# A change to a kernel

A Trainium2 kernel in Tile. Each change is traced through the code before it is run; then its result is given, and at the end why.

## The inputs

From the reference program:

~~~python
D_MODEL = 1024
BATCH = 1
SEQ = 512
DEPTH = 1
MLA_HEADS = 8
MLA_Q_RANK = 384
MLA_KV_RANK = 256
MLA_NOPE_DIM = 64
MLA_ROPE_DIM = 32
MLA_V_DIM = 64
MLA_QK_DIM = MLA_NOPE_DIM + MLA_ROPE_DIM
FOX_HEADS = 8
FOX_HEAD_DIM = 64
FOX_WIDTH = FOX_HEADS * FOX_HEAD_DIM
MIX_WIDTH = MLA_HEADS * MLA_V_DIM + FOX_WIDTH
ROPE_THETA = 10000.0
BLOCK_Q = 128
IN_SPLITS = (MLA_Q_RANK, MLA_KV_RANK, MLA_ROPE_DIM, FOX_WIDTH, FOX_WIDTH, FOX_WIDTH, FOX_HEADS)
IN_WIDTH = sum(IN_SPLITS)
PEER_HEADS = 8
N_KEYS = 128
N_EXPERTS = N_KEYS * N_KEYS
PEER_QDIM = 256
PEER_HALF = PEER_QDIM // 2
PEER_TOPK = 16
PEER_CHUNK = 64
EPS = 1e-6
kernel_name = "hybrid_mla_fox_peer_adaln_layer"
_drawn_inputs = setup_inputs
def setup_inputs(seed: int = 0) -> dict:
    key = jax.random.key(seed)
    ks = jax.random.split(key, 24)
    f32 = jnp.float32
    D = D_MODEL
    def nrm(k, shape, scale):
        return jax.random.normal(k, shape, f32) * scale
    def gain(k, n):
        return 1.0 + 0.02 * jax.random.normal(k, (n,), f32)
    x = jax.random.normal(ks[0], (BATCH, SEQ, D), f32)
    c = jax.random.normal(ks[1], (BATCH, D), f32)
    offset = jax.random.randint(ks[2], (BATCH, 1), 0, 1024, dtype=jnp.int32)
    positions = (offset + jnp.arange(SEQ, dtype=jnp.int32)[None, :]).astype(jnp.int32)
    return {
        "x": x,
        "c": c,
        "positions": positions,
        "w_ada": nrm(ks[3], (D, 6 * D), 0.5 * D ** -0.5),
        "b_ada": nrm(ks[4], (6 * D,), 0.01),
        "norm1_g": gain(ks[5], D),
        "w_in": nrm(ks[6], (D, IN_WIDTH), D ** -0.5),
        "mla_qa_g": gain(ks[7], MLA_Q_RANK),
        "mla_kva_g": gain(ks[8], MLA_KV_RANK),
        "w_uq": nrm(ks[9], (MLA_Q_RANK, MLA_HEADS * MLA_QK_DIM), MLA_Q_RANK ** -0.5),
        "w_ukv": nrm(ks[10], (MLA_KV_RANK, MLA_HEADS * (MLA_NOPE_DIM + MLA_V_DIM)), MLA_KV_RANK ** -0.5),
        "mla_q_g": gain(ks[11], MLA_QK_DIM),
        "mla_k_g": gain(ks[12], MLA_QK_DIM),
        "fox_q_g": gain(ks[13], FOX_HEAD_DIM),
        "fox_k_g": gain(ks[14], FOX_HEAD_DIM),
        "b_f": 2.0 + 0.5 * jax.random.normal(ks[15], (FOX_HEADS,), f32),
        "w_o": nrm(ks[16], (MIX_WIDTH, D), MIX_WIDTH ** -0.5),
        "norm2_g": gain(ks[17], D),
        "w_pq": nrm(ks[18], (D, PEER_HEADS * PEER_QDIM), D ** -0.5),
        "sub_keys": nrm(ks[19], (PEER_HEADS, 2, N_KEYS, PEER_HALF), PEER_HALF ** -0.5),
        "peer_u": nrm(ks[20], (N_EXPERTS, D), D ** -0.5),
        "peer_v": nrm(ks[21], (N_EXPERTS, D), PEER_HEADS ** -0.5),
    }
def setup_inputs(seed=0):
    import zlib
    import numpy as np
    out = dict(_drawn_inputs(seed))
    spreads = {}
    factors = {'b_ada': 5.929,
     'norm1_g': 8.0,
     'mla_qa_g': 8.0,
     'mla_kva_g': 8.0,
     'mla_q_g': 8.0,
     'mla_k_g': 8.0,
     'fox_q_g': 8.0,
     'fox_k_g': 8.0,
     'b_f': 4.512,
     'norm2_g': 6.703}
    for name, (base, spread) in spreads.items():
        noise = np.random.default_rng([zlib.crc32(name.encode()), seed]).standard_normal(out[name].shape)
        drawn = base * np.exp(spread * noise) if base else spread * noise
        out[name] = __import__('jax').numpy.asarray(drawn.astype(out[name].dtype))
    for name, factor in factors.items():
        out[name] = (out[name] * factor).astype(out[name].dtype)
    return out
~~~

## The kernel

This version passes the check below. Parts that the changes do not touch are left out, as marked.

~~~python
import math
from contextlib import ExitStack
import numpy as np
import concourse.bass as bass
import concourse.bacc as bacc
import concourse.tile as tile
from concourse import mybir
from concourse.bass_utils import run_bass_kernel_spmd
F32 = mybir.dt.float32
F32R = mybir.dt.float32r
F16 = mybir.dt.float16
I32 = mybir.dt.int32
U16 = mybir.dt.uint16
AF = mybir.ActivationFunctionType
OP = mybir.AluOpType
AX = mybir.AxisListType
PSUM = bass.MemoryType.PSUM
P = 128
S = 512
D = 1024
KD = D // P
NT = S // P
H = 8
QR, KVR, ND, RD, VD = 384, 256, 64, 32, 64
# ... lines 25 to 27 left out
NK = 128
TOPK = 16
NE = NK * NK
PAIRS = [(a, b) for a in range(TOPK) for b in range(TOPK) if (a + 1) * (b + 1) <= TOPK]
# ... lines 32 to 45 stand in the diff
        nb = TOPK // (a + 1)
        a2 = a
        while a2 < TOPK and TOPK // (a2 + 1) == nb:
            a2 += 1
        runs.append((col, a, a2 - a, nb))
        col += (a2 - a) * nb
        a = a2
    return runs
class Layer:
    def __init__(self, ctx, tc, I, out):
# ... lines 56 to 63 stand in the diff
        self.dr = pool("dr", 1, space=bass.MemoryType.DRAM)
    def bank(self, shape=(P, 512), name="bank"):
        return self.ps.tile(list(shape), F32, name=name, tag="bank")
    def k4(self, shape, name, dt=F32):
        return self.k4p.tile(list(shape), dt, name=name, tag="k4")
    def k3(self, shape, name, dt=F32):
        return self.k3p.tile(list(shape), dt, name=name, tag="k3")
    def sm(self, shape, name, dt=F32, bufs=None):
        return self.wk.tile(list(shape), dt, name=name, tag=name, **({"bufs": bufs} if bufs else {}))
    def rsqrt(self, out, ss, n, inv, tag):
        v = self.nc.vector
        nx, y, t = (self.sm([P, n], x + tag) for x in ("nx", "ry", "rt"))
        v.tensor_scalar(nx, ss, inv, EPS, op0=OP.mult, op1=OP.add)
# ... lines 77 to 82 left out
    def transposes(self, srcs, evac, rows=P):
        for j0 in range(0, len(srcs), 4):
            n = min(4, len(srcs) - j0)
            pb = self.bank()
            for j in range(n):
                self.nc.tensor.transpose(pb[:rows, j * P:(j + 1) * P], srcs[j0 + j], self.ident)
            evac(j0, n, pb[:rows, :n * P].rearrange("p (n t) -> p n t", n=n))
    def ecopy(self, dst, src, i=0):
# ... lines 91 to 97 left out
        def f(j, n, p):
            for q in range(n):
                d, s, x = dst[:, j + q, :], p[:, q, :], j + q
                if x % 2:
                    if b is None:
                        self.nc.vector.tensor_scalar(d, s, a[:, x:x + 1], None, op0=OP.mult)
                    else:
                        self.nc.vector.tensor_scalar(d, s, a[:, x:x + 1], b[:, x:x + 1], op0=OP.mult, op1=OP.add)
                else:
                    self.nc.scalar.activation(d, s, AF.Identity, scale=a[:, x:x + 1],
                                              bias=0.0 if b is None else b[:, x:x + 1])
        return f
    def mm(self, pb, lhs, rhs, kd):
        for k in range(kd):
            self.nc.tensor.matmul(pb, lhs(k), rhs(k), start=(k == 0), stop=(k == kd - 1))
    def setup(self):
        nc, cp, I = self.nc, self.cp, self.I
# ... lines 115 to 134 left out
        self.io16 = cp.tile([P, NK, OT], F16, name="io16")
# ... lines 136 to 153 left out
    def rope_tables(self):
        nc, cp, I = self.nc, self.cp, self.I
# ... lines 156 to 174 left out
        for _ in range(3):
# ... lines 176 to 183 left out
        for src, dst in ((r, sn), (rc, cs)):
            v.tensor_scalar(src, src, -top, top, op0=OP.max, op1=OP.min)
            nc.scalar.activation(dst, src, AF.Sin)
        sn, cs = (t.rearrange("p (a b) -> p a b", a=NT) for t in (sn, cs))
        self.rope = {}
        for j, name in enumerate("qk"):
            g1 = rg[:, j * RD:j * RD + hf][:, None, :].to_broadcast([P, NT, hf])
            g2 = rg[:, j * RD + hf:(j + 1) * RD][:, None, :].to_broadcast([P, NT, hf])
            c = cp.tile([P, NT, RD], F32, name="rc_" + name)
            s = cp.tile([P, NT, RD], F32, name="rs_" + name)
            v.tensor_tensor(out=c[:, :, :hf], in0=cs, in1=g1, op=OP.mult)
            v.tensor_tensor(out=c[:, :, hf:], in0=cs, in1=g2, op=OP.mult)
            v.scalar_tensor_tensor(out=s[:, :, :hf], in0=sn, scalar=-1.0, in1=g2, op0=OP.mult, op1=OP.mult)
            v.tensor_tensor(out=s[:, :, hf:], in0=sn, in1=g1, op=OP.mult)
            self.rope[name] = (c, s)
    def wload(self, src):
        w = self.w16.tile(list(src.shape), F32, name="w", tag="w")
        self.nc.sync.dma_start(w, src)
        return w
    def mod_sums(self, j, half):
        v = self.nc.vector
        w = self.wload(self.I["w_ada"][j, half])
        acc = self.k3([P, 512], "macc")
        v.tensor_scalar(acc, w[:, 0], self.csb[:, 0:1], None, op0=OP.mult)
        for k in range(1, KD):
            v.scalar_tensor_tensor(out=acc, in0=w[:, k], scalar=self.csb[:, k:k + 1], in1=acc, op0=OP.mult, op1=OP.add)
        return acc
    def mod_cols(self, j, name, bias, gain=None):
        nc = self.nc
        t = self.cp.tile([P, KD], F32, name=name)
        pb = self.bank()
        for half in range(2):
            acc = self.mod_sums(j, half)
            for q in range(4):
                c = half * 4 + q
                nc.tensor.matmul(pb[:, c:c + 1], acc[:, q * P:(q + 1) * P], self.ones[:, 0:1], start=True, stop=True)
        nc.vector.tensor_tensor(out=t, in0=pb[:, :KD], in1=self.cols[:, bias * KD:(bias + 1) * KD], op=OP.add)
        if gain is not None:
            nc.vector.scalar_tensor_tensor(out=t, in0=t, scalar=1.0, in1=self.cols[:, gain * KD:(gain + 1) * KD],
                                           op0=OP.add, op1=OP.mult)
        return t
    def mod_row(self, j, name, row):
        nc = self.nc
        t = self.k4([P, D], name)
        b = self.k4([P, D], name + "b")
        nc.sync.dma_start(b, self.I["rows"][row:row + 1, :].to_broadcast([P, D]))
        for half in range(2):
            c = slice(half * 512, (half + 1) * 512)
            acc = self.mod_sums(j, half)
            pb = self.bank()
            nc.tensor.matmul(pb, self.ones, acc, start=True, stop=True)
            nc.vector.tensor_tensor(out=t[:, c], in0=pb, in1=b[:, c], op=OP.add)
        return t
    def normed_T(self, dst, x, a, b):
        nc = self.nc
        h = self.k4([P, D], "xn")
        ss, rstd = self.sm([P, 1], "nss"), self.sm([P, 1], "nrs")
        nc.scalar.activation(h, x, AF.Square, accum_out=ss)
        self.rsqrt(rstd, ss, 1, 1.0 / D, "n")
        nc.vector.tensor_scalar(h, x, rstd, None, op0=OP.mult)
        self.transposes([h[:, k * P:(k + 1) * P] for k in range(KD)], self.scaled(dst, a, b))
    def latents(self, group, T):
        nc, I = self.nc, self.I
        v = nc.vector
        n1 = KVR + RD + H
        w0, w1 = self.wload(I["w_c0"]), self.wload(I["w_c1"])
        for i in group:
            hT = T[i]["hT"]
            pq, pk = self.bank(), self.bank()
            self.mm(pq[:, :QR], lambda k: hT[:, k, :], lambda k: w0[:, k, :], KD)
            self.mm(pk[:, :n1], lambda k: hT[:, k, :], lambda k: w1[:, k, :], KD)
            cl = self.k3([P, QR + KVR], "cl")
            kf = self.sm([P, RD + H], "kf", bufs=NT)
            ss, rs = self.sm([P, 3], "ssl", bufs=NT), self.sm([P, 2], "rsl")
            nc.scalar.activation(cl[:, :QR], pq[:, :QR], AF.Square, accum_out=ss[:, 0:1], scale=QR ** -0.5)
            nc.scalar.activation(cl[:, QR:], pk[:, :KVR], AF.Square, accum_out=ss[:, 1:2], scale=KVR ** -0.5)
            nc.scalar.activation(cl[:, :RD], pk[:, KVR:KVR + RD], AF.Square, accum_out=ss[:, 2:3])
            self.rsqrt(rs, ss[:, :2], 2, 1.0, "l")
            v.tensor_scalar(cl[:, :QR], pq[:, :QR], rs[:, 0:1], None, op0=OP.mult)
            v.tensor_scalar(cl[:, QR:], pk[:, :KVR], rs[:, 1:2], None, op0=OP.mult)
            v.tensor_copy(kf, pk[:, KVR:n1])
# ... lines 265 to 270 stand in the diff
        z, e, s2, pl = (self.sm([P, H], x) for x in ("fz", "fe", "fs", "fp"))
        v.tensor_tensor(out=z, in0=T["fl"], in1=self.bf, op=OP.add)
# ... lines 273 to 284 left out
        pb = self.bank()
        for j in range(i + 1):
            nc.tensor.matmul(pb[:, :H], self.tri if j == i else self.ones, self.logf[j],
                             start=(j == 0), stop=(j == i))
        T["fcum"] = self.sm([P, H], "fcum", bufs=NT)
        v.tensor_copy(T["fcum"], pb[:, :H])
    def mla_qkv(self, group, T):
        I = self.I
# ... lines 293 to 298 stand in the diff
        lT = T["lT"]
        HQ = H // 2
        pq = [self.bank() for _ in range(2)]
        for a in range(2):
            self.mm(pq[a][:, :HQ * QK], lambda k: lT[:, k, :], lambda k: wuq[:, k, a * HQ * QK:(a + 1) * HQ * QK], 3)
        pk, pv = self.bank(), self.bank()
        self.mm(pk, lambda k: lT[:, 3 + k, :], lambda k: wkv[:, k, :H * ND], 2)
        self.mm(pv, lambda k: lT[:, 3 + k, :], lambda k: wkv[:, k, H * ND:], 2)
        T["V"] = self.k4([P, 2, H, VD], "V")
        nc.scalar.copy(T["V"][:, 0].rearrange("p h d -> p (h d)"), pv)
        k3 = pk.rearrange("p (h d) -> p h d", h=H)
        q3 = [p[:, :HQ * QK].rearrange("p (h d) -> p h d", h=HQ) for p in pq]
        ss, rs = self.sm([P, 2, H], "ssa"), self.sm([P, 2, H], "rsa")
        qa, ka = self.k3([P, H, QK], "qa"), self.k3([P, H, QK], "ka")
        for a in range(2):
            nc.scalar.activation(qa[:, a * HQ:(a + 1) * HQ], q3[a], AF.Square)
        nc.scalar.activation(ka[:, :, :ND], k3, AF.Square)
# ... lines 316 to 319 left out
        for a in range(2):
            hs = slice(a * HQ, (a + 1) * HQ)
# ... lines 322 to 324 left out
        bc = lambda t, n: t[:, None, :].to_broadcast([P, H, n])
# ... lines 326 to 343 left out
    def head_transposes(self, dst, src, rows, gain):
# ... lines 345 to 349 left out
        self.transposes([src[:, h, :] for h in range(H)], ev, rows)
    def fox_qkv(self, group, T):
        nc, I = self.nc, self.I
        v = nc.vector
        for j, n in enumerate(("w_fk", "w_fq")):
            w = self.wload(I[n])
            for i in group:
                pb = self.bank()
                self.mm(pb, lambda k: T[i]["hT"][:, k, :], lambda k: w[:, k, :], KD)
                p3 = pb.rearrange("p (h d) -> p h d", h=H)
                f = self.k3([P, H, FD + 2], "f")
                ss, rs = self.sm([P, H], "ssb"), self.sm([P, H], "rsb")
                nc.scalar.activation(f[:, :, :FD], p3, AF.Square)
                v.tensor_reduce(out=ss, in_=f[:, :, :FD], axis=AX.X, op=OP.add)
                self.rsqrt(rs, ss, H, 1.0 / FD, "h")
                v.tensor_tensor(out=f[:, :, :FD], in0=p3, in1=rs[:, :, None].to_broadcast([P, H, FD]), op=OP.mult)
                nc.gpsimd.memset(f[:, :, FD + j:FD + 1 + j], 1.0)
                nc.gpsimd.tensor_copy(f[:, :, FD + 1 - j], T[i]["fcum"])
# ... lines 368 to 378 stand in the diff
        n = (i + 1) * P
# ... lines 380 to 386 stand in the diff
            for j in range(i + 1):
                nc.tensor.matmul(ps[:, j * P:(j + 1) * P], T[i][Q][:, h, :], T[j][K][:, h, :], start=True, stop=True)
            s = self.k3([P, S], "s")
            v.tensor_tensor_reduce(out=s[:, :n], in0=ps[:, :n], in1=self.mask[:, S - n:], op0=OP.add, op1=OP.min,
                                   scale=1.0, scalar=3e38, accum_out=mn[:, h:h + 1])
# ... lines 392 to 404 stand in the diff
        nc = self.nc
        for i in group:
            self.x[i] = self.k4([P, D], "x1")
            nc.sync.dma_start(self.x[i], self.I["x"][i * P:(i + 1) * P, :])
        for half in range(2):
            w = self.wload(self.I["w_o"][half])
            cs = slice(half * 512, (half + 1) * 512)
            for i in group:
                pb = self.bank()
                self.mm(pb, lambda k: T[i]["oT"][:, k, :], lambda k: w[:, k, :], KD)
# ... lines 415 to 426 stand in the diff
            ti = self.sm([P, len(group), 4, 2, TOPK], "ti", U16, bufs=4)
            for c in (2 * hh, 2 * hh + 1):
                w = self.wload(self.I["w_pq"][c])
                keys = self.k3([P, 4, NK], "keys")
                nc.sync.dma_start(keys, self.I["keys"][c])
                qT = self.k4([P, 4, n], "qpT")
                for j in range(4):
                    pb = self.bank()
                    self.mm(pb[:, :n], lambda k: w[:, k, j * P:(j + 1) * P], lambda k: hT[k // 4][:, k % 4, :], KD)
                    self.ecopy(qT[:, j, :], pb[:, :n], j)
                for a in range(len(group)):
                    pb = self.bank()
                    for j in range(4):
                        nc.tensor.matmul(pb[:, j * NK:(j + 1) * NK], qT[:, j, a * P:(a + 1) * P], keys[:, j, :],
                                         start=True, stop=True)
                    sc = self.k3([P, 4, NK], "sc")
                    nc.scalar.copy(sc.rearrange("p a b -> p (a b)"), pb)
                    for j in range(4):
# ... lines 445 to 459 stand in the diff
        self.normed_T(full, self.x[i], a2, b2)
        for q in range(2):
            nc.gpsimd.tensor_copy(hT[q][:, :, a * P:(a + 1) * P], full[:, q * 4:(q + 1) * 4, :])
        if i == SPARSE:
            self.h2 = self.k4([P, KD, P], "h2")
            self.transposes([full[:, k, :] for k in range(KD)], self.into(self.h2))
        else:
            t = DENSE.index(i) * P
            for q in range(4):
                hi, lo = self.hhi[q][:, :, t:t + P], self.hlo[q][:, :, t:t + P]
                nc.scalar.copy(hi, full[:, 2 * q:2 * q + 2, :])
                nc.gpsimd.tensor_tensor(out=lo, in0=full[:, 2 * q:2 * q + 2, :], in1=hi, op=OP.subtract)
    def top16(self, src, scratch, vals, idx):
        v = self.nc.vector
        v.max(out=vals[:, :8], in_=src)
        v.max_index(out=idx[:, :8], in_max=vals[:, :8], in_values=src)
        v.match_replace(out=scratch, in_to_replace=vals[:, :8], in_values=src, imm_value=-3e38)
        v.max(out=vals[:, 8:], in_=scratch)
        v.max_index(out=idx[:, 8:], in_max=vals[:, 8:], in_values=scratch)
    def select(self, tv, ti, ids, gate, hh, ng):
        nc = self.nc
        v = nc.vector
        R = ng * 4
        t1 = self.sm([P, R, 2, TOPK], "tif", bufs=1)
        v.tensor_copy(t1.rearrange("p r z k -> p (r z k)"), ti.rearrange("p a h z k -> p (a h z k)"))
        v.tensor_scalar(t1[:, :, 0, :], t1[:, :, 0, :], float(NK), None, op0=OP.mult)
        cand, cid = self.sm([P, R, NP], "cand", bufs=1), self.sm([P, R, NP], "cid", bufs=1)
        tv = tv.rearrange("p a h z k -> p (a h) z k")
        for col, a, na, nb in pair_runs():
            for src, dst in ((tv, cand), (t1, cid)):
                for q in range(1 if nb == 1 else na):
                    n = na if nb == 1 else nb
                    i0 = src[:, :, 0, a:a + n] if nb == 1 else src[:, :, 0, a + q:a + q + 1].to_broadcast([P, R, n])
                    i1 = src[:, :, 1, 0:1].to_broadcast([P, R, n]) if nb == 1 else src[:, :, 1, :n]
                    c0 = col + q * n
                    v.tensor_tensor(out=dst[:, :, c0:c0 + n], in0=i0, in1=i1, op=OP.add)
        ts, tp = self.sm([P, R, TOPK], "ts"), self.sm([P, R, TOPK], "tp", U16)
        tpf, idf = self.sm([P, R, TOPK], "tpf", bufs=1), self.sm([P, R, TOPK], "idf", bufs=1)
        c2 = self.sm([P, NP], "c2")
        for r in range(R):
            self.top16(cand[:, r], c2, ts[:, r], tp[:, r])
        v.tensor_copy(tpf, tp)
        for r in range(R):
# ... lines 503 to 508 stand in the diff
        v.tensor_tensor(out=tg, in0=ts, in1=ts[:, :, 0:1].to_broadcast([P, R, TOPK]), op=OP.subtract)
        nc.scalar.activation(tg, tg, AF.Exp)
        v.tensor_reduce(out=gs, in_=tg, axis=AX.X, op=OP.add)
        v.reciprocal(gs, gs)
        for a in range(ng):
            v.tensor_tensor(out=gate[:, a, 4 * hh:4 * hh + 4, :], in0=tg[:, 4 * a:4 * a + 4, :],
                            in1=gs[:, 4 * a:4 * a + 4][:, :, None].to_broadcast([P, 4, TOPK]), op=OP.mult)
    def gate_matrix(self, i, ids, gate):
        nc = self.nc
        v = nc.vector
        e = self.k3([P, 3, P], "e")
        ei = self.sm([P, 2, P], "ei", I32, bufs=1)
        v.tensor_scalar(ei[:, 0], ids, 7, None, op0=OP.logical_shift_right)
        v.tensor_scalar(ei[:, 1], ids, NK - 1, None, op0=OP.bitwise_and)
        v.tensor_copy(e[:, :2], ei)
        nc.scalar.activation(e[:, 2], gate, AF.Copy, scale=GSCALE)
        eT = self.k3([P, 3, P], "eT")
        pb = self.bank()
        for q in range(3):
            nc.tensor.transpose(pb[:, q * P:(q + 1) * P], e[:, q], self.ident)
        v.tensor_copy(eT.rearrange("p a b -> p (a b)"), pb[:, :3 * P])
        t0 = DENSE.index(i) * P
        e16 = self.sm([P, 4, P], "e16", F16, bufs=1)
        v.tensor_copy(e16[:, :3], eT[:, :3])
        v.tensor_tensor(out=e16[:, 3], in0=eT[:, 2], in1=e16[:, 2], op=OP.subtract)
        g16 = lambda t: t.rearrange("p (j t) -> p j t", t=OT)
# ... lines 535 to 554 stand in the diff
        t = self.k4([P, D], "gat")
        self.nc.gpsimd.indirect_dma_start(out=t, out_offset=None, in_=self.I[table],
                                          in_offset=bass.IndirectOffsetOnAxis(ap=ids[:, k:k + 1], axis=0))
        return t
    def sparse_steps(self, ids, gate):
        nc = self.nc
        v = nc.vector
        n = H * TOPK
        a = self.cp.tile([P, n], F32, name="sact")
        w = self.cp.tile([P, n], F32, name="swgt")
        self.y = self.k4([P, D], "y")
        scr = self.k4([P, D], "scr")
        h2 = self.h2.rearrange("p k t -> p (k t)")
        for b in range(0, n + TOPK, TOPK):
            for q in range(TOPK):
                if b < n:
                    k = b + q
                    u = self.gather("peer_u", ids, k)
                    v.tensor_tensor_reduce(out=scr, in0=u, in1=h2, op0=OP.mult, op1=OP.add, scale=1.0, scalar=0.0,
                                           accum_out=a[:, k:k + 1])
                    yield
                if b:
                    k = b - TOPK + q
                    t = self.gather("peer_v", ids, k)
                    if k == 0:
                        v.tensor_scalar(self.y, t, w[:, 0:1], None, op0=OP.mult)
                    else:
                        v.scalar_tensor_tensor(out=self.y, in0=t, scalar=w[:, k:k + 1], in1=self.y,
                                               op0=OP.mult, op1=OP.add)
                    yield
            if b < n:
                s = slice(b, b + TOPK)
                nc.scalar.activation(w[:, s], a[:, s], AF.Gelu_apprx_tanh)
                v.tensor_tensor(out=w[:, s], in0=w[:, s], in1=gate[:, s], op=OP.mult)
    def split(self, src, name):
        nc = self.nc
        hi, lo = self.k4(src.shape, name + "hi", F32R), self.k4(src.shape, name + "lo", F32R)
        nc.scalar.copy(hi, src)
        nc.vector.tensor_tensor(out=lo, in0=src, in1=hi, op=OP.subtract)
        return hi, lo
    def dense(self, sparse):
        st = {}
        self.acc = None
        for b in range(NK + 1):
            if b < NK:
                st[b] = self.dense_u(b)
            if b:
                self.dense_v(b - 1, *st.pop(b - 1))
            for _ in range(2):
                next(sparse, None)
        for _ in sparse:
            pass
        return self.acc
    def dense_u(self, b):
        nc, I = self.nc, self.I
        pe = nc.tensor
        ut = self.k4([P, KD, P], "ut")
        nc.sync.dma_start(ut, I["peer_uT"][b])
        vt = self.k4([P, D], "vt")
        nc.sync.dma_start(vt, I["peer_v"][b * P:(b + 1) * P, :])
        if b % GI == 0:
            self.gt = self.w16.tile([P, NG, GI, GT], F32, name="gt", tag="w")
            nc.sync.dma_start(self.gt, self.G[:, :, b:b + GI, :])
        uh, ul = self.split(ut, "u")
        pa = self.bank()
        A = pa[:, :ND_T]
        for k in range(KD):
            hh, hl = (x[k // 2][:, k % 2, :] for x in (self.hhi, self.hlo))
            pe.matmul(A, uh[:, k, :], hh, start=(k == 0), stop=False)
            pe.matmul(A, uh[:, k, :], hl, start=False, stop=False)
            pe.matmul(A, ul[:, k, :], hh, start=False, stop=(k == KD - 1))
        if b % 2 == 0:
            self.ge2 = self.k3([P, 2, ND_T], "ge")
        ge = self.ge2[:, b % 2]
        nc.scalar.activation(ge, A, AF.Gelu_apprx_tanh)
        grp = lambda t: t.rearrange("p (g t) -> p g t", g=NG)
        nc.vector.tensor_tensor(out=grp(ge), in0=grp(ge), in1=self.gt[:, :, b % GI, :], op=OP.mult)
        whl = self.k3([P, 2, ND_T], "whl", F32R)
        wh, wl = whl[:, 0], whl[:, 1]
        nc.scalar.copy(wh, ge)
        nc.vector.tensor_tensor(out=wl, in0=ge, in1=wh, op=OP.subtract)
        return (wh, wl) + self.split(vt, "v")
    def dense_v(self, b, wh, wl, vh, vl):
        if self.acc is None:
            self.acc = [[self.bank(name="acc") for _ in range(2)] for _ in DENSE]
        for t in range(len(DENSE)):
            ts = slice(t * P, (t + 1) * P)
            for w, v in ((wh, vh), (wh, vl), (wl, vh)):
                for half in range(2):
                    self.nc.tensor.matmul(self.acc[t][half], w[:, ts], v[:, half * 512:(half + 1) * 512],
                                          start=(b == 0 and w is wh and v is vh), stop=(b == NK - 1 and w is wl))
    def finish(self, i, parts, g2):
        nc = self.nc
        y, x = self.k4([P, D], "fy"), self.k4([P, D], "fx")
        nc.sync.dma_start(x, self.xd[i])
        for half, p in enumerate(parts):
            cs = slice(half * 512, (half + 1) * 512)
            nc.vector.tensor_tensor(out=y[:, cs], in0=p, in1=g2[:, cs], op=OP.mult)
            nc.gpsimd.tensor_tensor(out=y[:, cs], in0=y[:, cs], in1=x[:, cs], op=OP.add)
# ... lines 654 to 660 stand in the diff
        T = [{} for _ in range(NT)]
# ... lines 662 to 695 stand in the diff
        for t, i in enumerate(DENSE):
            self.finish(i, acc[t], g2)
def layout(x, c, positions, w_ada, b_ada, norm1_g, w_in, mla_qa_g, mla_kva_g, w_uq, w_ukv, mla_q_g, mla_k_g,
           fox_q_g, fox_k_g, b_f, w_o, norm2_g, w_pq, sub_keys, peer_u, peer_v):
    A = np.ascontiguousarray
    a = lambda t: np.asarray(t)
    kp = lambda w: A(a(w).reshape(-1, P, w.shape[-1]).transpose(1, 0, 2))
    w_in = a(w_in)
    b = np.cumsum([0, QR, KVR, RD, H * FD, H * FD, H * FD, H])
    part = [w_in[:, b[j]:b[j + 1]] for j in range(7)]
    cols = lambda w, n: A(a(w).reshape(KD, P, -1, n).transpose(2, 1, 0, 3))
    kv = a(w_ukv).reshape(KVR, H, 2, ND).transpose(0, 2, 1, 3).reshape(KVR, 2 * H * ND)
    ba = a(b_ada).reshape(6, D)
    return {
        "x": A(a(x).reshape(S, D)),
        "c": A(a(c).reshape(KD, P).T),
        "pos": A(a(positions).astype(np.int32, copy=False).reshape(NT, P).T),
# ... lines 713 to 729 left out
def kernel(**inputs):
    arrays = layout(**inputs)
    nc = bacc.Bacc("TRN2", target_bir_lowering=False, num_devices=1)
    I = {n: nc.dram_tensor("in_" + n, v.shape, mybir.dt.from_np(v.dtype), kind="ExternalInput").ap()
# ... lines 734 to 739 left out
~~~

## The check

Each version is built for the chip and then run in the instruction-level simulator with its race detector on. The run must end, and the outputs must be finite and agree with the reference within bounds. A version can fail by a data race, a semaphore race, a deadlock, NaN or inf, wrong values, a read of memory that it has not written, or a refusal by the build. The simulator fills memory that was never written with NaN and refuses most reads of bytes that still belong to an earlier tile. Tile gives a tile its slot at its first write; tiles of one tag take their slots in the order in which the code first writes them, while other ready work may be reordered; a deadlock over slots is found when the kernel is built.

## Change 1, to the kernel above

~~~diff
--- before.py
+++ after.py
@@ -32,14 +32,13 @@
 NP = len(PAIRS)
 BIG = 1e30
 SPARSE = 3
-GROUPS = [[0, 1], [2, 3]]
 DENSE = [0, 1, 2]
 ND_T = len(DENSE) * P
 GT = 32
 NG = ND_T // GT
 GI = 8
 GSCALE = 4096.0
-OT = 16
+OT = 8
 def pair_runs():
     runs, col, a = [], 0, 0
     while a < TOPK:
@@ -56,8 +55,8 @@
         self.tc, self.nc, self.I, self.out = tc, tc.nc, I, out
         pool = lambda name, bufs=1, **k: ctx.enter_context(tc.tile_pool(name=name, bufs=bufs, **k))
         self.cp = pool("cp")
-        self.w16 = pool("w16", 2)
-        self.k4p = pool("k4", 28)
+        self.w16 = pool("w16", 3)
+        self.k4p = pool("k4", 23)
         self.k3p = pool("k3", 8)
         self.wk = pool("wk", 2)
         self.ps = pool("ps", 8, space=PSUM)
@@ -265,6 +264,7 @@
             lT = self.k3([P, 5, P], "lT")
             self.transposes([cl[:, k * P:(k + 1) * P] for k in range(5)], self.scaled(lT, self.latg))
             T[i].update(kpe=kf[:, :RD], fl=kf[:, RD:], sspe=ss[:, 2:3], lT=lT)
+            yield
     def forget(self, i, T):
         nc = self.nc
         v = nc.vector
@@ -293,6 +293,7 @@
         wuq, wkv = self.wload(I["w_uq"]), self.wload(I["w_ukv"])
         for i in group:
             self.mla_tile(i, T[i], wuq, wkv)
+            yield
     def mla_tile(self, i, T, wuq, wkv):
         nc = self.nc
         v, g = nc.vector, nc.gpsimd
@@ -368,11 +369,13 @@
                 name = ("Kb", "Qb")[j]
                 T[i][name] = self.k4([FD + 2, H, P], name)
                 self.head_transposes(T[i][name], f, FD + 2, self.qcol_b if j else None)
+                yield
         w = self.wload(I["w_fv"])
         for i in group:
             pb = self.bank()
             self.mm(pb, lambda k: T[i]["hT"][:, k, :], lambda k: w[:, k, :], KD)
             nc.scalar.copy(T[i]["V"][:, 1].rearrange("p h d -> p (h d)"), pb)
+            yield
     def attention(self, i, T, g):
         nc = self.nc
         v = nc.vector
@@ -380,7 +383,7 @@
         Q, K = (("Qa", "Ka"), ("Qb", "Kb"))[g]
         if "oT" not in T[i]:
             T[i]["oT"] = self.k4([P, KD, P], "oT")
-        po = self.bank()
+        po = [self.bank() for _ in range(2)]
         mn, sm = self.sm([P, H], "amn"), self.sm([P, H], "asm")
         for h in range(H):
             ps = self.bank()
@@ -392,13 +395,19 @@
             nc.scalar.activation(s[:, :n], s[:, :n], AF.Exp, scale=-1.0, bias=mn[:, h:h + 1], accum_out=sm[:, h:h + 1])
             pT = self.k3([P, NT, P], "pT")
             self.transposes([s[:, j * P:(j + 1) * P] for j in range(i + 1)], self.into(pT, h))
+            p0 = (h % 4) * 2 * VD
             for j in range(i + 1):
-                nc.tensor.matmul(po[:, h * VD:(h + 1) * VD], pT[:, j, :], T[j]["V"][:, g, h, :],
+                nc.tensor.matmul(po[h // 4][:, p0:p0 + 2 * VD], pT[:, j, :], T[j]["V"][:, g, h // 2 * 2:h // 2 * 2 + 2, :],
                                  start=(j == 0), stop=(j == i))
+            yield
         v.reciprocal(sm, sm)
         o = self.k3([P, H, VD], "o")
-        v.tensor_tensor(out=o, in0=po.rearrange("p (h d) -> p h d", h=H), in1=sm[:, :, None].to_broadcast([P, H, VD]),
-                        op=OP.mult)
+        for q in range(4):
+            hs = slice(2 * q, 2 * q + 2)
+            for z in range(2):
+                h = 2 * q + z
+                src = po[h // 4][:, (h % 4) * 2 * VD + z * VD:(h % 4) * 2 * VD + (z + 1) * VD]
+                v.tensor_scalar(o[:, h], src, sm[:, h:h + 1], None, op0=OP.mult)
         o = o.rearrange("p h d -> p (h d)")
         self.transposes([o[:, k * P:(k + 1) * P] for k in range(4)], self.into(T[i]["oT"][:, 4 * g:4 * g + 4, :], g))
     def out_proj(self, group, T, g1):
@@ -415,12 +424,14 @@
                 t = self.k3([P, 512], "og")
                 nc.vector.tensor_tensor(out=t, in0=pb, in1=g1[:, cs], op=OP.mult)
                 nc.gpsimd.tensor_tensor(out=self.x[i][:, cs], in0=self.x[i][:, cs], in1=t, op=OP.add)
+                yield
     def scores(self, group, a2, b2):
         nc = self.nc
         n = len(group) * P
         hT = [self.k4([P, KD // 2, n], "h2T") for _ in range(2)]
         for a, i in enumerate(group):
             self.transposed_h2(i, a, hT, a2, b2)
+            yield
         R = []
         for hh in range(2):
             tv = self.sm([P, len(group), 4, 2, TOPK], "tv", bufs=4)
@@ -445,15 +456,17 @@
                         s2 = self.sm([P, NK], "sc2", bufs=1)
                         h, z = 2 * (c % 2) + j // 2, j % 2
                         self.top16(sc[:, j, :], s2, tv[:, a, h, z], ti[:, a, h, z])
+                    yield
             R.append((tv, ti))
-        return R
+        self.R[group[0]] = R
     def choose(self, group, R):
         ids, gate = (self.cp.tile([P, len(group), H, TOPK], dt, name=x + str(group[0]))
                      for x, dt in (("ids", I32), ("gate", F32)))
         for hh, (tv, ti) in enumerate(R):
-            self.select(tv, ti, ids, gate, hh, len(group))
+            yield from self.select(tv, ti, ids, gate, hh, len(group))
         f = lambda t, a: t[:, a].rearrange("p h k -> p (h k)")
-        return {i: (f(ids, a), f(gate, a)) for a, i in enumerate(group)}
+        for a, i in enumerate(group):
+            self.chosen[i] = f(ids, a), f(gate, a)
     def transposed_h2(self, i, a, hT, a2, b2):
         nc = self.nc
         full = self.k4([P, KD, P], "h2Tt")
@@ -503,6 +516,7 @@
             for k in range(TOPK):
                 v.scalar_tensor_tensor(out=c2, in0=self.io[:, :NP], scalar=tpf[:, r, k:k + 1], in1=cid[:, r],
                                        op0=OP.is_equal, op1=OP.mult, accum_out=idf[:, r, k:k + 1])
+            yield
         for a in range(ng):
             v.tensor_copy(ids[:, a, 4 * hh:4 * hh + 4, :], idf[:, 4 * a:4 * a + 4, :])
         gs, tg = self.sm([P, R], "gs"), self.sm([P, R, TOPK], "tg", bufs=1)
@@ -535,20 +549,21 @@
         for c in range(P // GT):
             st = self.w16.tile([P, NK, GT], F32, name="gst", tag="w")
             for q in range(0, GT, OT):
-                o1, o2, hi, lo = (self.k4([P, NK, OT], x, F16) for x in ("o1", "o2", "ohi", "olo"))
+                o12, hl = (self.k4([P, 2, NK, OT], x, F16) for x in ("o12", "ohl"))
                 bc = lambda z: e16[:, z, c * GT + q:c * GT + q + OT][:, None, :].to_broadcast([P, NK, OT])
-                v.tensor_tensor(out=o1, in0=self.io16, in1=bc(0), op=OP.is_equal)
-                v.tensor_tensor(out=o2, in0=self.io16, in1=bc(1), op=OP.is_equal)
-                v.tensor_tensor(out=hi, in0=o1, in1=bc(2), op=OP.mult)
-                nc.gpsimd.tensor_tensor(out=lo, in0=o1, in1=bc(3), op=OP.mult)
+                v.tensor_tensor(out=o12[:, 0], in0=self.io16, in1=bc(0), op=OP.is_equal)
+                v.tensor_tensor(out=o12[:, 1], in0=self.io16, in1=bc(1), op=OP.is_equal)
+                v.tensor_tensor(out=hl[:, 0], in0=o12[:, 0], in1=bc(2), op=OP.mult)
+                nc.gpsimd.tensor_tensor(out=hl[:, 1], in0=o12[:, 0], in1=bc(3), op=OP.mult)
                 for t4 in range(0, OT, 4):
                     pb = self.bank()
                     for t in range(4):
-                        for z, o in enumerate((hi, lo)):
-                            nc.tensor.matmul(pb[:, t * P:(t + 1) * P], o2[:, :, t4 + t], o[:, :, t4 + t],
+                        for z in range(2):
+                            nc.tensor.matmul(pb[:, t * P:(t + 1) * P], o12[:, 1, :, t4 + t], hl[:, z, :, t4 + t],
                                              start=(z == 0), stop=(z == 1))
                     nc.scalar.activation(st[:, :, q + t4:q + t4 + 4].rearrange("p i t -> p t i"),
                                          pb.rearrange("p (t i) -> p t i", t=4), AF.Copy, scale=1.0 / GSCALE)
+                yield
             g = t0 // GT + c
             nc.sync.dma_start(self.G[:, g], st)
     def gather(self, table, ids, k):
@@ -654,7 +669,6 @@
         nc.sync.dma_start(self.out[i * P:(i + 1) * P, :], y)
     def build(self):
         nc = self.nc
-        self.order = [i for g in GROUPS for i in g]
         self.setup()
         b1 = self.mod_cols(0, "b1", 0)
         a1 = self.mod_cols(1, "a1", 1, 4)
@@ -662,34 +676,51 @@
         self.hhi, self.hlo = ([self.k4([P, 2, ND_T], x, F32R) for _ in range(4)] for x in ("hhi", "hlo"))
         self.G = self.dr.tile([P, NG, NK, GT], F32, name="G")
         self.xd = [self.dr.tile([P, D], F32, name=f"xd{i}") for i in range(NT)]
-        mods, R = None, []
-        for group in GROUPS:
+        self.R, self.chosen = {}, {}
+        mods = []
+        def base(group):
             for i in group:
                 T[i]["hT"] = self.k4([P, KD, P], "hT")
                 x = self.k4([P, D], "x")
                 nc.sync.dma_start(x, self.I["x"][i * P:(i + 1) * P, :])
                 self.normed_T(T[i]["hT"], x, a1, b1)
-            self.latents(group, T)
-            self.mla_qkv(group, T)
+                yield
+            yield from self.latents(group, T)
+            yield from self.mla_qkv(group, T)
             for i in group:
                 self.forget(i, T[i])
-            self.fox_qkv(group, T)
+            yield from self.fox_qkv(group, T)
+        def mix(group):
             for i in group:
-                self.attention(i, T, 0)
-                self.attention(i, T, 1)
-            if mods is None:
-                mods = self.mod_row(2, "g1", 0), self.mod_cols(3, "b2", 2), self.mod_cols(4, "a2", 3, 5)
-            g1, b2, a2 = mods
-            self.out_proj(group, T, g1)
+                yield from self.attention(i, T, 0)
+                yield from self.attention(i, T, 1)
+            if not mods:
+                mods.extend((self.mod_row(2, "g1", 0), self.mod_cols(3, "b2", 2), self.mod_cols(4, "a2", 3, 5)))
+            yield from self.out_proj(group, T, mods[0])
             for i in group:
                 nc.sync.dma_start(self.xd[i], self.x[i])
-            R.append(self.scores(group, a2, b2))
-        for group, r in zip(GROUPS, R):
-            for i, s in self.choose(group, r).items():
-                if i == SPARSE:
-                    sparse = self.sparse_steps(*s)
-                else:
-                    self.gate_matrix(i, *s)
+            yield from self.scores(group, mods[2], mods[1])
+        def gates(group):
+            yield from self.choose(group, self.R[group[0]])
+            for i in group:
+                if i in DENSE:
+                    yield from self.gate_matrix(i, *self.chosen[i])
+        def weave(main, fill, n):
+            for _ in main:
+                for _ in range(n):
+                    next(fill, None)
+            for _ in fill:
+                pass
+        def chain(*gs):
+            for g in gs:
+                yield from g()
+        for _ in chain(lambda: base([0, 1]), lambda: mix([0, 1])):
+            pass
+        weave(chain(lambda: base([2, 3]), lambda: mix([2])), gates([0, 1]), 1)
+        weave(mix([3]), gates([2]), 1)
+        for _ in gates([3]):
+            pass
+        sparse = self.sparse_steps(*self.chosen[SPARSE])
         g2 = self.mod_row(5, "g2", 1)
         acc = self.dense(sparse)
         self.finish(SPARSE, [self.y[:, :512], self.y[:, 512:]], g2)
~~~

### Trace

1. Hunks in order.
   - `GROUPS` is removed and `OT` goes 16 to 8, so `io16` becomes [128,128,8] F16.
   - Pool `w16` goes 2 to 3 slots, and pool `k4` goes 28 to 23 slots.
   - `latents`, `mla_qkv`, `fox_qkv`, `attention`, `out_proj`, `scores`, `choose`, `select` and `gate_matrix` gain `yield`.
   - `attention` uses two `bank` tiles `po`, 128 output columns per head, and a per-head scale.
   - `scores` and `choose` store into `self.R` and `self.chosen`.
   - `gate_matrix` packs four k4 tiles into two, `o12` and `ohl`.
   - `build` runs base and mix for [0,1], then base([2,3]) and mix([2]) woven with gates([0,1]), then mix([3]) woven with gates([2]), then gates([3]).

2. Does the removal of `GROUPS` or `self.order` leave a reader? The printed lines have none. The left-out lines do not show one either way.

3. Do the new attention columns fit? For h=0, p0=0. For h=3, p0=384, ending at 512. For h=4, p0=0 in `po[1]`. For h=7, p0=384. Each output is 128 fp32 columns and stays inside one 2 KiB bank. The rhs is `V[:, g, h // 2 * 2:..+2, :]`: for h=5 this is heads 4 and 5. The reader takes z=1, columns 128+64 to 256, which is head 5 weighted by head 5's pT. The mapping is right.

4. Does `start=(j == 0)` of head h+1 spoil head h? The Trainium skill's PSUM page says a first matmul clears bits over the bank and leaves the data. Head h's group has finished (j==i) before head h+1 begins in the same bank on the in-order PE, so its sums stay. Fill matmuls go to other bank tiles. The suspicion closes at `stop=(j == i)`.

5. `o12`: 2*128*8*2 = 4096 bytes, the k4 slot size. The gpsimd product reads `o12[:, 0]` in SBUF, which is legal. For OT=8, q takes 0, 8, 16, 24 and t4 takes 0, 4, so 32 columns of `st` are filled. The operand `o12[:, 1, :, t4 + t]` has 128 elements at step 8, which matches the output rows.

6. Space: w16 grows by one 16 KiB slot (`[P, NK, GT]` F32 is 16384 bytes), k4 shrinks by 5*4 = 20 KiB and `io16` by 2 KiB. The net is 6 KiB smaller. Ids and gates for groups 0, 2, 3 hold 2+1+1 rows, the same total as before. Tags `tv` and `ti` have four slots: [0,1] takes two, [2] takes two, and [3] takes two after gates([0,1]) ends. This closes.

7. k4 slots: 23 exist. Which k4 tiles are live when phase two begins?
   - `Ka`, `Kb` and `V` of tiles 0 and 1 are read by `attention(i)` through `T[j][K]` and `T[j]["V"]` up to i=3: 6 tiles. `Kb` and `V` are printed as k4. The allocations of `Qa` and `Ka` stand in left-out lines of `mla_tile` and are examined in step 10.
   - `g1` comes from `mod_row` and is kept in `mods[0]` for the later out_proj calls: 1 tile.
   - `hhi` and `hlo`, eight tiles, are first written in `transposed_h2` for tile 0 by `nc.scalar.copy(hi, ...)` and the subtraction. They are read until `dense_u` ends: 8 tiles.
   - The sum is 15.
   - Phase one's own peak is 7 + x1 2 + xn 1 + full 1 + h2T 2 + 8 = 21, so it fits.

8. Phase two, base([2,3]), in code order of first writes:
   - `hT` for 2 and 3 makes 17. `x` and `xn` come and go, at 19 at most.
   - mla_tile(2) writes `V`, `Qa`, `Ka`, making 20. mla_tile(3) makes 23. Every slot is taken.
   - fox_qkv, j=0, i=2 writes `T[i]["Kb"] = self.k4(...)`: the 24th tile. `Kb` of 3 and `Qb` of 2 and 3 would make 27.
   - The former pool of 28 held this peak of 27. The new pool of 23 does not.
   - The fill contributes no k4 tile here. base has 2+2+2+4+2 = 12 yields, and gates([0,1]) spends its first 16 yields in `select`, which uses `wk` only.

9. Could reordered work free a slot first?
   - `hT` of 2 and 3 is freed only after the `w_fv` matmuls, which need bank tiles later in code order. For each of the four fox passes (fk 2, fk 3, fq 2, fq 3), `head_transposes` fills two banks, because `transposes` takes four heads at a time. Their evacuation writes `Kb` or `Qb`, which has no slot.
   - So fk 2 holds 2 banks, fk 3 makes 4, fq 2 makes 6, and fq 3 makes 8. The projection `pb` of each pass is released once `f` is computed, so all four pairs can fill. The `w_fv` bank is then the ninth, and `pool("ps", 8)` has eight. `hT` stays held.
   - `Qa` of 2 and 3 is freed only by attention, whose `ps` banks come later still in the same tag.
   - `Ka`, `Kb` and `V` of 0 and 1 wait on attention(3). `g1` waits on the last out_proj. `hhi` and `hlo` wait on dense.
   - No holder can leave. The third w16 slot lets the `w_fv` load be issued, but it supplies neither bank nor k4 slot.

10. Do `Qa` and `Ka` really sit in k4? The line is left out. Each is [96, 8, 128] fp32, which is 4 KiB. The k3 pool has eight slots, used continually by `s`, `pT` and `f`, and its printed tiles are 3 KiB or less, so four `Ka` held to the end would choke it. A home of their own for four `Ka` plus queries would add at least 24 KiB to the former 32+112+24 KiB of the three large pools, with `wk` and `cp` beside them, against about 208 KiB. k4 is the fitting place, and the former 28 against a peak of 27 agrees. If they were elsewhere, base would peak at 13+8 = 21 and this cycle would vanish. That is the one weak link.

11. Phase three, briefly: `weave(mix([3]), gates([2]), 1)` adds `oT`, `x1`, `h2` and the fill's two tiles. It is reached only if phase two is built.

12. Generator order: `self.chosen[SPARSE]` is set by gates([3]) before `sparse_steps` reads it, and `self.R[3]` by scores([3]). `mods` is filled by mix([0,1]) before any later use. xd[3] is written in mix([3]) before `finish`. No missing name is seen.

13. Weighing: the attention rewrite, the packing and the chaining come out arithmetically right. The k4 pool is the fault: 15 long-lived tiles plus 12 for base([2,3]) against 23 slots, with the eight PSUM banks stopping any early release. The forecast is a slot cycle met when the kernel is built, before any value is computed. It rests on `Qa` and `Ka` being k4 tiles.

Verdict before the run: it deadlocks (chance of passing: 10 in 100).

### Result

The version deadlocked.

~~~text
DeadlockException: Deadlock detected!
Tile Kb_2620 (needed by I-2626, InstTensorCopy from kernel.py::348) is waiting for a slot of tag 'k4' of pool 'k4' (bufs=23); all of that tag's slots are held by Ka_2388, Ka_2487, Ka_488, Ka_571, Kb_684, Kb_729, Qa_2389, Qa_2488, V_2345, V_2444, V_445, V_528, g1_1306, hT_1994, hT_2122, hhi_216, hhi_217, hhi_218, hhi_219, hlo_220, hlo_221, hlo_222, hlo_223.
Tile ei_4014 (needed by I-4015, InstTensorScalarPtr from kernel.py::535) is waiting for a slot of tag 'ei' (without tag= or offset=, a tile's tag is its name) of pool 'wk' (bufs=1); all of that tag's slots are held by ei_3127.
Tile bank_2915 (needed by I-2916, InstMatmult from kernel.py::111) is waiting for a slot of tag 'bank' (without tag= or offset=, a tile's tag is its name) of pool 'ps' (bufs=8); all of that tag's slots are held by bank_2621, bank_2627, bank_2682, bank_2688, bank_2745, bank_2751, bank_2885, bank_2891.
If the tiles on a line above must be live at the same time, raise bufs= for their tag or give some of them another tag.
  line 767, in kernel: with tile.TileContext(nc) as tc, ExitStack() as ctx:
~~~

## Trying a fix

Steps 7 to 9 found it: `Kb_2620` is the 24th tile, and its 23 holders are step 7's fifteen plus `hT`, `V`, `Qa`, `Ka` for tiles 2 and 3; `bank_2915` is step 9's ninth bank. Preparing tile 3 after `mix([2])` removes three tiles from the peak.

~~~diff
--- before.py
+++ after.py
@@ -57,5 +57,5 @@
         self.cp = pool("cp")
         self.w16 = pool("w16", 3)
-        self.k4p = pool("k4", 23)
+        self.k4p = pool("k4", 24)
         self.k3p = pool("k3", 8)
         self.wk = pool("wk", 2)
@@ -717,5 +717,7 @@
         for _ in chain(lambda: base([0, 1]), lambda: mix([0, 1])):
             pass
-        weave(chain(lambda: base([2, 3]), lambda: mix([2])), gates([0, 1]), 1)
+        weave(chain(lambda: base([2]), lambda: mix([2])), gates([0, 1]), 1)
+        for _ in base([3]):
+            pass
         weave(mix([3]), gates([2]), 1)
         for _ in gates([3]):
~~~

Code order now peaks at 24 k4 tiles: nine `Ka`, `Kb`, `V`, `g1`, eight splits and six for tile 3. The first woven phase reaches 22; `gates([2])` packs only after `attention(3)` frees every `Ka`. One slot adds 4 KiB, still 2 KiB below the passing kernel. `w16` needs at most three. A second fault in left-out lines or the unexecuted attention rewrite remains possible, but the counts favour passing. Chance of passing: 86 in 100.

The patched version passed the check.

The run confirms that the patched version builds, finishes and agrees with the reference; it was not run on a chip. It cures the fault: in code order `base([3])` comes after the last read of tile 2's queries, and 24 slots hold the new peak. Given up are weaving `base([3])` with `gates([0, 1])` and sharing weight loads between tiles 2 and 3. Raising `bufs` to 27 is another place, at 10 KiB above the first kernel; that was not built, and the printed lines do not show whether it fits in SBUF. Neither hunk was tested alone.

## Why change 1 failed

The deciding rule comes from the stated check and the tool's message: a tile gets its slot at its first write, tiles of one tag are first written in code order, and a cycle over slots is refused when the kernel is built. Before the change, 28 slots held the peak of 27, so every write into `Kb` or `Qb` could get a slot and the transposes could release their banks.

The trace in hindsight. The forecast was right, and by the real cause. Steps 7 to 9 decided it, and their counts for phase two hold. Step 7's 21 for phase one is too high: it counts the first tile's `x1` beside `hhi` and `hlo`, which in code order are first written after its last read. Phase one fits either way.

Step 10 rested on left-out lines for `Qa` and `Ka`. The message settles that both are k4 tiles. It does not settle steps 3 to 5, since that build was refused before any value was computed.

The patched version leaves the attention rewrite and the `o12` packing as they were, so its pass bears those steps out. The trace named no second fault, and the run of the patched version showed none.

To carry over. When a change lowers a shared tag's `bufs` or lets more of its tiles live at once, count the live tiles at the busiest phase, including those written early and read only at the end. Then check whether anything that would free one must first get a slot, of this tag or of another such as the PSUM banks here, whose holders wait for the same tag.
